# A change to a kernel

A Trainium2 kernel in raw Bass. Each change is traced through the code before it is run; then its result is given, and at the end why.

## The inputs

From the reference program:

~~~python
D_MODEL = 1024
BATCH = 1
SEQ = 256
DEPTH = 1
GDN_HEAD_K = 128
GDN_HEAD_V = 128
GDN_HEADS = D_MODEL // GDN_HEAD_V
GDN_CONV = 4
GDN_CHUNK = 64
GDN_QK_DIM = GDN_HEADS * GDN_HEAD_K
GDN_V_DIM = GDN_HEADS * GDN_HEAD_V
GDN_CONV_DIM = 2 * GDN_QK_DIM + GDN_V_DIM
ATT_HEAD_DIM = 128
ATT_HEADS = D_MODEL // ATT_HEAD_DIM
ATT_KV_HEADS = 2
ATT_Q_DIM = ATT_HEADS * ATT_HEAD_DIM
ATT_KV_DIM = ATT_KV_HEADS * ATT_HEAD_DIM
IDX_HEADS = 8
IDX_DIM = 64
TOPK_MAX = 256
Q_BLOCK = 128
ROPE_THETA = 500000.0
ROPE_FRACTION = 4
D_FF = 4 * D_MODEL
EPS = 1e-6
IN_SPLITS = (GDN_CONV_DIM, GDN_V_DIM, GDN_HEADS, GDN_HEADS,
             ATT_Q_DIM, ATT_KV_DIM, ATT_KV_DIM,
             IDX_HEADS * IDX_DIM, IDX_DIM, IDX_HEADS,
             D_MODEL, D_MODEL)
IN_PROJ_DIM = (GDN_CONV_DIM + GDN_V_DIM + 2 * GDN_HEADS + ATT_Q_DIM + 2 * ATT_KV_DIM
               + IDX_HEADS * IDX_DIM + IDX_DIM + IDX_HEADS + 2 * D_MODEL)
CHUNK = 64
HEAD_DIM = 64
N_RET_HEADS = 8
def setup_inputs(seed=0):
    out = dict(first_inputs(seed))
    for name, value in second_inputs(seed + 1).items():
        if name != "x":
            out[name + "_2"] = value
    return out
def setup_inputs(seed=0):
    import zlib
    import numpy as np
    out = dict(_drawn_inputs(seed))
    spreads = {}
    factors = {'gdn_norm_g': 7.23,
     'q_norm_g': 8.0,
     'k_norm_g': 8.0,
     'norm_mlp_g': 2.917,
     'g_mix_2': 4.637,
     'g_ret_out_2': 8.0,
     'g_fox_q_2': 8.0,
     'g_fox_k_2': 8.0,
     'g_xattn_2': 8.0,
     'g_mem_2': 8.0,
     'g_xq_2': 8.0,
     'g_xk_2': 8.0,
     'g_ffn_2': 15.438}
    for name, (base, spread) in spreads.items():
        noise = np.random.default_rng([zlib.crc32(name.encode()), seed]).standard_normal(out[name].shape)
        drawn = base * np.exp(spread * noise) if base else spread * noise
        out[name] = __import__('jax').numpy.asarray(drawn.astype(out[name].dtype))
    for name, factor in factors.items():
        out[name] = (out[name] * factor).astype(out[name].dtype)
    return out
~~~

## The kernel

This version passes the check below. Parts that the changes do not touch are left out, as marked.

~~~python
from contextlib import ExitStack
import concourse.bass as bass
from concourse import mybir
F32 = mybir.dt.float32
F32R = mybir.dt.float32r
ALU = mybir.AluOpType
ACT = mybir.ActivationFunctionType
AX_X = mybir.AxisListType.X
P = 128
SEQ = 256
NT = SEQ // P
D = 1024
# ... lines 13 to 29 left out
C_ID, C_ONES, C_CUM, C_ZERO, C_TRI, C_TRIX, C_NEG, C_LEV = 0, 128, 256, 384, 512, 640, 768, 896
# ... lines 31 to 76 left out
def build(nc, x_in, norm_mix_g, w_in, conv_w, a_log, dt_bias, gdn_norm_g, q_norm_g, k_norm_g, w_out,
# ... lines 78 to 81 left out
    with ctx:
# ... lines 83 to 85 left out
        def sem(name):
            if name not in named:
                named[name] = ctx.enter_context(nc.semaphore(name))
            return named[name]
# ... lines 90 to 100 left out
        B_GB = segment("gate_b", win, 7256, [512] * 2)
        B_Z = segment("z", win, 3072, [512] * 2)
        B_GA = segment("gate_a", win, 6232, [512] * 2)
# ... lines 104 to 133 left out
        ident = cst[:, C_ID:C_ID + P]
        junk = sb("junk", [P, D], mybir.dt.bfloat16)
        G = [[ctx.enter_context(nc.psum_tensor(f"gemm{s}{t}", [P, NCOL], F32)) for t in range(NT)] for s in range(2)]
        M = [ctx.enter_context(nc.psum_tensor(f"mixbank{i}", [P, NCOL], F32)) for i in range(4)]
        NORMS = dict(mix=0, mlp=1, mix2=2, xattn=3, mem=4, ffn=5)
        MIXER = 24800
        a1 = ExitStack()
        ar = sb("mix1", [P, MIXER], F32, a1)
# ... lines 142 to 156 left out
        def view(base, at, *shape):
            n = 1
            for s in shape:
                n *= s
            v = base[:, at:at + n]
            if len(shape) == 1:
                return v
            names = "abcd"[:len(shape)]
            return v.rearrange(f"p ({' '.join(names)}) -> p {' '.join(names)}", **dict(zip(names, shape)))
        def spread(ap, axis, n):
            v = ap.unsqueeze(axis)
            shape = list(v.shape)
            shape[axis] = n
            return v.to_broadcast(shape)
        PA = view(ar, 0, NT, A_W)
        PQ = view(ar, 4272, NT, 3072)
        ZG = view(ar, 10416, NT, D)
        OA = view(ar, 12464, NT, 8, 128)
        TMP = view(ar, 14512, 2, NCOL)
        YT = view(ar, 15536, 24, SEQ)
        hidden_rows, conv_rows = ar[:, 4272:4400], ar[:, 4400:4528]
        SQ = view(ar, 15536, NT, 10, 128)
        qT = view(ar, 15536, 8, SEQ)
        kT = view(ar, 17584, 2, SEQ)
        iqT = view(ar, 18096, 4, SEQ)
        ikT = view(ar, 19120, SEQ)
        IKD = view(ar, 19376, NT, 2, 64)
        SC = view(ar, 19632, NT, SEQ)
        BIAS = view(ar, 20144, NT, SEQ)
        RT = view(ar, 20656, 4, NT * 160)
        RTI = view(ar, 21936, 4, NT * 72)
        RL = view(ar, 22512, 8, SEQ)
        LM = view(ar, 20656, 2, NCOL)
        PTS = view(ar, 22512, 2, NCOL)
        GU = view(ar, 0, 16, P)
# ... lines 192 to 211 stand in the diff
        HRS, QRS = st(24, 2), st(26, 2)
        SSA, RNA = st(28, 20), st(48, 20)
# ... lines 214 to 224 stand in the diff
        MHALF = st(540, 64)
        FL = st(608, 16).rearrange("p (t h) -> p t h", t=2)
        SSF, RNF = SSK, RQK
        SSX, RNX = st(28, 8), st(48, 16)
        XSC = st(68, 8)
        MU, VAR, RSTD = GA_, BT, EG
        RS5H, RS5Q = st(624, 2), st(626, 2)
# ... lines 232 to 238 left out
        rqT = view(ar2, T0, 4, SEQ)
        rkT = view(ar2, T0 + 1024, 4, SEQ)
# ... lines 241 to 246 left out
        qaT = view(ar2, T0, 8, SEQ)
        kaT = view(ar2, T0 + 2048, 8, SEQ)
# ... lines 249 to 254 left out
        xqT = view(ar2, T0, 8, SEQ)
        xkT = view(ar2, T0 + 2048, 8, SEQ)
# ... lines 257 to 317 left out
        def _(pe):
            act_w = (s_hi, s_lo)
            def mm(b, i=None, stat=act_w, turned=None, hidden=None, quarters=None):
                blk = blocks[b]
                pairs = range(blk["kt"] // 2) if quarters is None else quarters
                if b >= 2 and pairs[0] == 0:
                    pe.wait_ge(sem("ev0"), at(b - 1, 2, i))
                    pe.wait_ge(sem("ev1"), at(b - 1, 2, i))
                for pair in pairs:
                    c = 2 * pair // CK
                    n = blk["chunk0"] + c
                    kn, width = chunk_shape(b, c)
                    if 2 * pair == CK * c:
                        pe.wait_ge(sem("split_lo_pool" if pool_chunk(b, c) else "split_lo"), at(low_parts(b, c), 4, i))
                    if turned is not None:
                        pe.wait_ge(sem("turn_lo"), turned - KT // 2 + pair + 1)
                    if hidden is not None:
                        pe.wait_ge(sem(hidden), pair + 1)
                    early = b in EARLY and 2 * pair == blk["kt"] - 2
                    tiles = [(kt, t) for kt in (2 * pair, 2 * pair + 1) for t in range(NT)]
                    for kt, t in sorted(tiles, key=lambda tile: tile[1]) if early else tiles:
                        o = G[b % 2][t][:, 0:width]
                        hi, lo = (s[:, kt, P * t:P * t + P] for s in stat)
                        wh, wl = (s[:, n % SLOTS, kt - CK * c, 0:width] for s in (w_hi, w_lo))
                        nc.tensor.matmul(o, hi, wh, start=kt == 0, stop=False)
                        nc.tensor.matmul(o, hi, wl, start=False, stop=False)
                        last = nc.tensor.matmul(o, lo, wh, start=False, stop=kt == blk["kt"] - 1)
                        if early and t == 0 and kt == blk["kt"] - 1:
                            last.then_inc(sem("first_tile"), 1)
                    if kt == CK * c + kn - 1:
                        last.then_inc(sem("mm_done"), 1)
# ... lines 349 to 359 left out
            nc.tensor.transpose(M[0][:, 0:8], hidden_rows[0:8, :], ident[0:8, 0:8]).then_inc(sem("vec_pe"), 1)
# ... lines 361 to 364 left out
            nc.tensor.transpose(M[0][:, 128:224], conv_rows[0:96, :], ident[0:96, 0:96]).then_inc(sem("vec_pe"), 1)
# ... lines 366 to 388 left out
            for t in range(NT):
                for par in (0, 1) if t == 0 else (1, 0):
                    for q in range(4):
                        bank = par if t == 0 else 2 * par + q // 2
# ... lines 393 to 460 left out
            pe.wait_ge(sem("ev0"), B_Q + 6)
# ... lines 462 to 464 left out
            nc.tensor.matmul(M[2][:, 16:32], cst[:, C_ONES:C_ONES + P], GA_, start=True, stop=True).then_inc(sem("gdn_gc"), 1)
            def conv_in(e):
# ... lines 467 to 470 left out
                for j in range(2):
                    for t in range(NT):
                        c = P * (2 * e + j)
                        last = nc.tensor.transpose(M[e % 3][:, (2 * j + t) * P:(2 * j + t + 1) * P], PQ[:, t, c:c + P], ident)
                last.then_inc(sem("conv_pe"), 1)
            def conv_back(e):
# ... lines 477 to 481 left out
                else:
                    pe.wait_ge(sem("gdn_vb"), e - 8)
                for j in range(2):
                    for t in range(NT):
                        last = nc.tensor.transpose(M[3][:, (2 * j + t) * P:(2 * j + t + 1) * P], YT[:, 2 * e + j, P * t:P * t + P], ident)
# ... lines 487 to 493 left out
                src = GU[:, 4 * u:4 * u + 4, :].rearrange("p a b -> p (a b)")
                nc.tensor.matmul(M[u % 2][:, :], cst[:, C_ONES:C_ONES + P], src, start=True, stop=True).then_inc(sem("gdn_bc"), 1)
            for e in range(15):
                if e < 12:
# ... lines 498 to 508 stand in the diff
                elif u == 1:
# ... lines 510 to 535 stand in the diff
                    last = nc.tensor.matmul(o, lhsT[:, 4 * u + q, :], blocks_of(rhs[:, 4 * u + q, :], lv, odd), start=True, stop=True)
# ... lines 537 to 551 stand in the diff
                        pe.wait_ge(sem("inv_xt"), u + 1)
                    unit(u, PS, XT, lv, 1).then_inc(sem("inv_tp"), 1)
                if lv < LEVELS - 1:
                    for u in range(4):
                        pe.wait_ge(sem("inv_xt"), 4 * lv + u + 1)
                        for q in range(4):
                            last = nc.tensor.transpose(M[u][:, P * q:P * q + P], XT[:, 4 * u + q, :], ident)
                        last.then_inc(sem("inv_xp"), 1)
            pe.wait_ge(sem("inv_xt"), 4 * LEVELS)
            for half in range(2):
                for q in range(4):
# ... lines 563 to 568 stand in the diff
                    last = nc.tensor.matmul(M[2 + half][:, P * q:P * q + P], XT[:, h, :], VB[:, 0, h, :], start=True, stop=True)
                last.then_inc(sem("gdn_u"), 1)
            mm(B_GA + 1, quarters=[0])
            for half in range(2):
                pe.wait_ge(sem("gdn_uc"), half + 1)
                for q in range(4):
                    h = 4 * half + q
                    last = nc.tensor.matmul(M[2 + half][:, P * q:P * q + P], KD[:, h, :], UV[:, 0, h, :], start=True, stop=True)
                last.then_inc(sem("st_kv"), 1)
            for half in range(2):
                pe.wait_ge(sem("gdn_wc"), half + 1)
                for q in range(4):
                    h = 4 * half + q
                    last = nc.tensor.matmul(M[half][:, P * q:P * q + P], QK[:, h, :], UV[:, 0, h, :], start=True, stop=True)
                last.then_inc(sem("o_pe"), 1)
            for half in range(2):
                pe.wait_ge(sem("st_new"), half + 1)
                for q in range(4):
                    h = 4 * half + q
                    nc.tensor.matmul(M[2 + half][:, P * q:P * q + P], XT[:, 8 + h, :], VB[:, 1, h, :], start=True, stop=False)
                    last = nc.tensor.matmul(M[2 + half][:, P * q:P * q + P], WT[:, h, :], ST[:, h, :], start=False, stop=True)
                last.then_inc(sem("st_ws"), 1)
            for half in range(2):
                pe.wait_ge(sem("o_copied"), half + 1)
                for q in range(4):
                    h = 4 * half + q
                    last = nc.tensor.matmul(M[half][:, P * q:P * q + P], YT[:, h, P:2 * P], ST[:, h, :], start=True, stop=True)
                last.then_inc(sem("o_pe"), 1)
            for half in range(2):
                pe.wait_ge(sem("st_v"), half + 1)
                for q in range(4):
                    h = 4 * half + q
                    last = nc.tensor.matmul(M[2 + half][:, P * q:P * q + P], QK[:, 8 + h, :], UV[:, 1, h, :], start=True, stop=True)
# ... lines 602 to 607 left out
            turn(xtile, lambda q: [("ev0", B_O + 1 + q // 2), ("ev1", B_O + 1 + q // 2), ("turn_lo", 8)])
            def hidden(b, i=None):
                pe.wait_ge(sem("hid_sq"), at(b + 1, 2, i))
                for q in range(2):
                    bank = M[2 * (b % 2) + q]
# ... lines 613 to 634 left out
            turn(xtile, lambda q: [("ev0", B_DN + 1 + q // 2), ("ev1", B_DN + 1 + q // 2), ("hid_lo", 16)])
# ... lines 636 to 708 left out
            turn(xtile, lambda q: [("ev0", B_O2 + 1 + q // 2), ("ev1", B_O2 + 1 + q // 2), ("turn_lo", 24)])
# ... lines 710 to 713 left out
                        pe.wait_ge(sem("ev0"), B_XQ + 1 + (e - 4) // 2)
# ... lines 715 to 740 left out
            turn(xtile, lambda q: [("ev0", B_XO + 1 + q // 2), ("ev1", B_XO + 1 + q // 2), ("turn_lo", 32)])
# ... lines 742 to 768 left out
        def _(act):
            seen = {}
            def sig(ins, name):
                seen[name] = seen.get(name, 0) + 1
                ins.then_inc(sem(name), 1)
            def own(name):
                act.wait_ge(sem(name), seen[name])
            def split(b, c, i=None):
                n = blocks[b]["chunk0"] + c
                kn, width = chunk_shape(b, c)
                act.wait_ge(sem(f"loaded{n % SLOTS}"), at(16 * (n // SLOTS + 1), 16, i))
                nc.scalar.activation(w_hi[:, n % SLOTS, 0:kn, 0:width], raw[:, n % SLOTS, 0:kn, 0:width], ACT.Copy)\
                    .then_inc(sem("split_hi"), 1)
# ... lines 782 to 789 left out
            def project(b, dst, scale, i=None):
                mm_finished(b, i)
                nc.scalar.activation(dst, G[b % 2][0][:, 0:blocks[b]["n"]], ACT.Copy, scale=scale).then_inc(sem("ev0"), 1)
# ... lines 793 to 808 left out
            act.dma_start(ident, consts[:, C_ID:C_ID + P]).then_inc(sem("ident_in"), 16)
# ... lines 810 to 823 left out
            act.wait_ge(sem("ev0"), 5)
# ... lines 825 to 851 left out
            for n, (bank, h0) in enumerate(((2, 1), (3, 5), (0, 0), (1, 4))):
                act.wait_ge(sem("scores"), 3 + n)
                nc.scalar.activation(RL[:, h0:h0 + 3:2, :], M[bank].rearrange("p (a b) -> p a b", a=2), ACT.Relu).then_inc(sem("relu"), 1)
# ... lines 855 to 888 left out
            nc.scalar.activation(EG, GC[:, 0:16], ACT.Exp)
            nc.scalar.activation(ED, GC[:, 16:32], ACT.Exp).then_inc(sem("gdn_e"), 1)
            act.wait_ge(sem("stat_ss"), 2)
            def taken_back(e):
                act.wait_ge(sem("back_pe"), e + 1)
                if e >= 2:
                    act.wait_ge(sem("back_act"), e - 1)
                bank = M[3]
                for j in range(2):
                    for t in range(NT):
                        n = 2 * j + t
                        c = 16 * (e // 4) + 8 * t + 2 * (e % 4) + j
                        ins = nc.scalar.activation(junk[:, P * (4 * (e % 2) + n):][:, 0:P], bank[:, P * n:P * n + P], ACT.Square, accum_out=SSK[:, c:c + 1])
                if e >= 4:
                    h = 2 * (e % 4)
                    ins = nc.scalar.activation(KN[:, :, h:h + 2, :].rearrange("p t j d -> p j t d"), bank.rearrange("p (j t d) -> p j t d", j=2, t=2), ACT.Copy)
                ins.then_inc(sem("back_act"), 1)
            for e in range(13):
                if e < 12:
                    act.wait_ge(sem("conv_pe"), e + 1)
                    for j in range(2):
# ... lines 910 to 921 stand in the diff
                        gate(b, G[b % 2][t][:, :], t, HRS[:, t:t + 1]).then_inc(sem("gb_tanh"), 1)
                if e in (1, 2, 5, 6, 9, 10):
                    split(B_GB + 1 + e // 4, (e - 1) % 4)
                if e == 12:
                    for t in range(NT):
                        sig(gate(B_Z, ZG[:, t, 0:NCOL], t, HRS[:, t:t + 1]), "z_tanh")
                    begin(B_Z + 1)
            for u in range(4):
                act.wait_ge(sem("gdn_dm"), u + 1)
# ... lines 931 to 939 stand in the diff
                    act.wait_ge(sem("inv_p"), 4 * lv + u + 1)
                    nc.scalar.activation(blocks_of(PS[:, 4 * u:4 * u + 4, :], lv, 0), half_bank(M[u], lv), ACT.Copy).then_inc(sem("inv_pc"), 1)
                if lv < LEVELS - 1:
                    for u in range(4):
                        act.wait_ge(sem("inv_xp"), 4 * (lv - 1) + u + 1)
                        new = blocks_of(M[u].rearrange("p (a b) -> p a b", a=4), lv, 0)
                        nc.scalar.activation(blocks_of(XI[:, 4 * u:4 * u + 4, :], lv, 0), new, ACT.Copy).then_inc(sem("inv_x"), 1)
                        if lv == 4 and u < 2:
                            gate(B_GA, TMP[:, u], u, HRS[:, u:u + 1], []).then_inc(sem(f"ev{u}"), 1)
            for half in range(2):
                if half == 0:
                    begin(B_GA + 1)
                act.wait_ge(sem("gdn_w"), half + 1)
                nc.scalar.activation(WT[:, 4 * half:4 * half + 4, :], M[half].rearrange("p (a b) -> p a b", a=4), ACT.Copy, scale=-1.0).then_inc(sem("gdn_wc"), 1)
            for half in range(2):
                act.wait_ge(sem("st_kv"), half + 1)
                nc.scalar.activation(ST[:, 4 * half:4 * half + 4, :], M[2 + half].rearrange("p (a b) -> p a b", a=4), ACT.Copy).then_inc(sem("st_new"), 1)
            def output_squares(t):
                for h in range(8):
                    ins = nc.scalar.activation(junk[:, P * h:P * h + P], O1[:, t, h, :], ACT.Square, accum_out=SSO[:, 8 * t + h:8 * t + h + 1])
                ins.then_inc(sem("o_sq"), 1)
            for half in range(2):
                act.wait_ge(sem("o_pe"), half + 1)
                sig(nc.scalar.activation(O1[:, 0, 4 * half:4 * half + 4, :], M[half].rearrange("p (a b) -> p a b", a=4), ACT.Copy), "o_copied")
# ... lines 964 to 969 left out
            for t in range(NT):
                gate(B_GA + 1, TMP[:, t], t, HRS[:, t:t + 1], [("gate_used", 1)]).then_inc(sem(f"ev{t}"), 1)
# ... lines 972 to 976 left out
            act.wait_ge(sem("ev0"), B_UP)
            act.wait_ge(sem("ev1"), B_UP)
            squares(1, x)
            def square_hidden(b, i=None):
                for t in range(NT):
                    act.wait_ge(sem(f"ev{t}"), at(B_UP + b + 1, 2, i))
# ... lines 983 to 1003 left out
            act.wait_ge(sem("ev0"), B_2)
# ... lines 1005 to 1014 left out
            for e, dst in ((0, rqT[:, 0:2, :]), (2, rkT[:, 0:2, :])):
                act.wait_ge(sem("retT"), e + 1)
                nc.scalar.activation(dst, M[e].rearrange("p (a b) -> p a b", a=2), ACT.Copy).then_inc(sem("ret_act"), 1)
# ... lines 1018 to 1021 left out
            act.wait_ge(sem("ev0"), B_2 + 6)
# ... lines 1023 to 1029 left out
            for t in range(NT):
                act.wait_ge(sem("ret_o"), t + 1)
                nc.scalar.activation(MG2[:, t, 0:NCOL], M[2 + t][:, :], ACT.Copy).then_inc(sem("ret_oc"), 1)
# ... lines 1033 to 1036 left out
            act.wait_ge(sem("ev0"), B_2 + 4)
# ... lines 1038 to 1050 left out
            for e in range(0, 8, 2):
                act.wait_ge(sem("foxT_pe"), e + 1)
                dst = (qaT if e < 4 else kaT)[0:66, 2 * (e % 4):2 * (e % 4) + 2, :]
                nc.scalar.activation(dst, M[e % 4][0:66, :].rearrange("p (a b) -> p a b", a=2), ACT.Copy).then_inc(sem("foxT_act"), 1)
# ... lines 1055 to 1065 left out
            act.wait_ge(sem("ev0"), B_O2)
# ... lines 1067 to 1070 left out
            act.wait_ge(sem("ev0"), B_XQ)
# ... lines 1072 to 1074 left out
            for k in range(2):
                begin(B_XQ + k)
                project(B_XQ + k, XQ[:, 0, NCOL * k:NCOL * k + NCOL], RS[:, 8:9])
                act.wait_ge(sem("ev0"), B_XQ + k + 1)
# ... lines 1079 to 1088 left out
                for e in (4 * k, 4 * k + 2):
                    act.wait_ge(sem("xT_pe"), e + 1)
                    dst = (xkT if e < 4 else xqT)[:, 2 * (e % 4):2 * (e % 4) + 2, :]
                    nc.scalar.activation(dst, M[e % 4].rearrange("p (a b) -> p a b", a=2), ACT.Copy).then_inc(sem("xT_act"), 1)
# ... lines 1093 to 1099 left out
            act.wait_ge(sem("ev0"), B_GU)
# ... lines 1101 to 1103 left out
            def gate_tanh(p, i=None):
# ... lines 1105 to 1107 left out
                for t in range(NT):
                    if i is not None or p > 0:
                        act.wait_ge(sem(f"ev{t}"), at(b - 1, 2, i))
                    nc.scalar.activation(sg2[:, 0, t, 0:n], G[b % 2][t][:, 0:n], ACT.Tanh, scale=RS5H[:, t:t + 1]).then_inc(sem("gate_tanh"), 1)
            def scale_hidden(p, i=None):
                n = blocks[B_GU + 2 * p]["n"]
                for t in range(NT):
                    act.wait_ge(sem(f"ev{t}"), at(B_GU + 2 * p + 2, 2, i))
# ... lines 1116 to 1147 left out
        def _(dve):
            seen = {}
            V = nc.vector
            def sig(ins, name):
                seen[name] = seen.get(name, 0) + 1
                ins.then_inc(sem(name), 1)
            def link(ins):
                sig(ins, "dve_step")
                dve.wait_ge(sem("dve_step"), seen["dve_step"])
            def split(b, c, i=None):
                if pool_chunk(b, c):
                    return
                n = blocks[b]["chunk0"] + c
                kn, width = chunk_shape(b, c)
                dve.wait_ge(sem("split_hi"), at(n + 1, 4, i))
                s = n % SLOTS
                V.tensor_tensor(w_lo[:, s, 0:kn, 0:width], raw[:, s, 0:kn, 0:width], w_hi[:, s, 0:kn, 0:width].bitcast(F32), ALU.subtract)\
                    .then_inc(sem("split_lo"), 1)
# ... lines 1166 to 1176 left out
            def residual(b, half, last=False):
                for t in range(NT):
# ... lines 1179 to 1184 left out
                    ins.then_inc(sem("x_final") if last else sem(f"ev{t}"), 1)
# ... lines 1186 to 1224 left out
            dve.wait_ge(sem("ev0"), 5)
# ... lines 1226 to 1239 left out
            for t in range(NT):
                ins = V.tensor_tensor(heads[:, t], heads[:, t], spread(RNA[:, 10 * t:10 * t + 10], 2, P), ALU.mult)
            link(ins)
            for t in range(NT):
                V.tensor_tensor(heads[:, t, 0:8], heads[:, t, 0:8], spread(vec[:, V_QG:V_QG + P], 1, 8), ALU.mult)
                ins = V.tensor_tensor(heads[:, t, 8:10], heads[:, t, 8:10], spread(vec[:, V_KG:V_KG + P], 1, 2), ALU.mult)
            link(ins)
            ca, sa = (spread(cst[:, C_ROPE_A + 32 * k:C_ROPE_A + 32 * k + 32].rearrange("p (t d) -> p t d", t=2), 2, 10) for k in range(2))
            prods = [RT[:, k].rearrange("p (t h d) -> p t h d", t=2, h=10) for k in range(4)]
            sig(rotate(heads[:, :, :, 0:16], heads[:, :, :, 16:32], ca, sa, prods, V, link), "att_rot")
            begin(B_Q + 1)
            project(B_Q + 1, PQ[:, 1, NCOL:2 * NCOL], RS[:, 1:2])
            for t in range(NT):
# ... lines 1253 to 1255 left out
                for h in range(1, 8):
# ... lines 1257 to 1259 left out
                    elif t == 0:
                        sig(ins, "acc")
                        dve.wait_ge(sem("acc"), 1)
                    else:
                        link(ins)
                diag = SC[:, t, P * t:P * t + P]
                link(V.tensor_tensor(diag, diag, cst[:, C_TRIX:C_TRIX + P], ALU.add))
# ... lines 1267 to 1273 stand in the diff
                                   spread(SP[:, 40:48], 1, 2), ALU.mult, ALU.mult).then_inc(sem("gdn_g"), 1)
            project(B_Q + 2, PQ[:, 1, NCOL * 2:NCOL * 3], RS[:, 1:2])
            for e, dst in ((4, qT[:, 0:2, :]), (6, qT[:, 4:6, :])):
                dve.wait_ge(sem("attT_pe"), e + 1)
                V.tensor_copy(dst, M[e % 4].rearrange("p (a b) -> p a b", a=2)).then_inc(sem("attT_dve"), 1)
# ... lines 1279 to 1297 left out
            def attention(work, scale, width, mask, lm, pts, dst):
# ... lines 1299 to 1323 left out
                def normed(k):
# ... lines 1325 to 1329 left out
                    V.tensor_tensor(dst(t, hs), M[3][:, 0:width * len(hs)].rearrange("p (a b) -> p a b", b=width),
                                    spread(RSUM[:, a:a + len(hs)], 2, width), ALU.mult).then_inc(sem("att_norm"), 1)
# ... lines 1332 to 1347 left out
            def silu(e):
                dve.wait_ge(sem("conv_tanh"), e + 1)
                y = YT[:, 2 * e:2 * e + 2, :]
                sig(V.scalar_tensor_tensor(y, M[e % 3].rearrange("p (a b) -> p a b", a=2), 1.0, y, ALU.add, ALU.mult), "gdn_y")
            def z_block(b, half):
                for t in range(NT):
                    dve.wait_ge(sem("z_tanh"), 2 * half + t + 1)
                    cols = ZG[:, t, NCOL * half:NCOL * half + NCOL]
                    V.scalar_tensor_tensor(cols, cols, 1.0, G[b % 2][t][:, :], ALU.add, ALU.mult).then_inc(sem(f"ev{t}"), 1)
            def decays(u):
                dve.wait_ge(sem("gdn_bc"), u + 1)
                for q in range(4):
                    n = 4 * u + q
                    ins = V.scalar_tensor_tensor(DM[:, n, :], M[u % 2][:, P * q:P * q + P], GC[:, n:n + 1], cst[:, C_NEG:C_NEG + P], ALU.subtract, ALU.add)
                ins.then_inc(sem("gdn_dm"), 1)
            dve.wait_ge(sem("gdn_gc"), 1)
            sig(V.tensor_copy(GC, M[2][:, 0:32]), "gdn_gcc")
            dve.wait_ge(sem("gdn_gcc"), 1)
            sig(V.tensor_tensor(GC[:, 16:32], GC[:, 16:32], GC[:, 0:16], ALU.subtract), "gdn_gcc")
            oa = OA.rearrange("p t h d -> p t (h d)")
            for e in range(16):
                if e < 12:
                    dve.wait_ge(sem("conv_act"), e + 1)
                    for tap in range(1, 4):
                        for j in range(2):
                            ct = 2 * e + j
                            y = YT[:, ct, tap:SEQ]
                            ins = V.scalar_tensor_tensor(y, M[e % 3][:, SEQ * j:SEQ * j + SEQ - tap], cw[:, 3 - tap, ct:ct + 1], y, ALU.mult, ALU.add)
                        if tap < 3:
                            link(ins)
                    sig(ins, "conv_dve")
                if 1 <= e <= 12:
                    silu(e - 1)
# ... lines 1381 to 1389 stand in the diff
                    for t in range(NT):
                        dve.wait_ge(sem("gb_tanh"), 2 * (b - B_GB) + t + 1)
                        V.scalar_tensor_tensor(oa[:, t, cols], G[b % 2][t][:, :], 1.0, oa[:, t, cols], ALU.add, ALU.mult).then_inc(sem(f"ev{t}"), 1)
                if e == 12:
                    z_block(B_Z, 0)
                    dve.wait_ge(sem("back_act"), 8)
                    V.tensor_scalar(SSK, SSK, 0.25, EPS, ALU.mult, ALU.add).then_inc(sem("gdn_ms"), 1)
                if 12 <= e < 14:
# ... lines 1398 to 1437 stand in the diff
                for t in range(NT):
                    dve.wait_ge(sem(f"ev{t}"), b + 1)
                    ins = V.scalar_tensor_tensor(ZG[:, t, cols], TMP[:, t], 1.0, ZG[:, t, cols], ALU.add, ALU.mult)
                sig(ins, "gate_used")
            for lv in range(1, LEVELS):
                for u in range(4):
                    n = slice(4 * u, 4 * u + 4)
                    dve.wait_ge(sem("inv_tp"), 4 * (lv - 1) + u + 1)
                    odd = blocks_of(XT[:, n, :], lv, 1)
# ... lines 1447 to 1452 stand in the diff
                    gate_a(B_GA, 0)
# ... lines 1454 to 1463 stand in the diff
                link(V.tensor_tensor(SSO[:, c], SSO[:, c], FSQ[:, c], ALU.mult))
                V.tensor_scalar(SSO[:, c], SSO[:, c], EPS, None, ALU.add).then_inc(sem("o_ms"), 1)
            def output_factors(t):
                c = slice(8 * t, 8 * t + 8)
                dve.wait_ge(sem("o_rs"), t + 1)
                link(V.tensor_tensor(RSO[:, c], RSO[:, c], FQ[:, c], ALU.mult))
                link(V.tensor_tensor(O1[:, t], O1[:, t], spread(RSO[:, c], 2, P), ALU.mult))
            def times_z(t):
                o = O1[:, t].rearrange("p h d -> p (h d)")
                link(V.tensor_tensor(o, o, ZG[:, t], ALU.mult))
            output_norm(0)
            for half in range(2):
                hh = slice(4 * half, 4 * half + 4)
                dve.wait_ge(sem("o_pe"), 3 + half)
                ins = V.tensor_tensor(O1[:, 1, hh, :], M[half].rearrange("p (a b) -> p a b", a=4), spread(EG[:, 8 + 4 * half:12 + 4 * half], 2, P), ALU.mult)
            link(ins)
            for half in range(2):
                hh = slice(4 * half, 4 * half + 4)
                dve.wait_ge(sem("o_pe"), 5 + half)
                sig(V.tensor_tensor(O1[:, 1, hh, :], M[2 + half].rearrange("p (a b) -> p a b", a=4), O1[:, 1, hh, :], ALU.add), "o_raw")
# ... lines 1484 to 1488 left out
            halves = [(slice(NCOL * n, NCOL * n + NCOL), O1[:, :, 4 * n:4 * n + 4, :].rearrange("p t h d -> p t (h d)")) for n in range(2)]
            cols, o = halves[0]
            sig(V.scalar_tensor_tensor(o, oa[:, :, cols], 0.5, o, ALU.mult, ALU.add), "o_done")
            cols, o = halves[1]
            for t in range(NT):
                dve.wait_ge(sem(f"ev{t}"), B_GA + 2)
# ... lines 1495 to 1507 left out
            def relu(b, i=None):
                mm_finished(B_UP + b, i)
                for t in range(NT):
                    if i is not None or b >= 2:
                        dve.wait_ge(sem("hid_pe"), at(2 * (b - 2) + 2, 4, i))
                    V.tensor_scalar(hid[:, b % 2, t], G[(B_UP + b) % 2][t][:, :], RS[:, 2 + t:3 + t], 0.0, ALU.mult, ALU.max).then_inc(sem(f"ev{t}"), 1)
# ... lines 1514 to 1547 left out
                    dve.wait_ge(sem("ev0"), B_2 + 2)
# ... lines 1549 to 1587 left out
            dve.wait_ge(sem("ev0"), B_2 + 8)
# ... lines 1589 to 1694 left out
            def gate_mul(p, i=None):
                b = B_GU + 2 * p
                n = blocks[b]["n"]
                for t in range(NT):
                    dve.wait_ge(sem("gate_tanh"), at(2 * p + t + 1, 2, i))
                    V.scalar_tensor_tensor(sg2[:, 1, t, 0:n], sg2[:, 0, t, 0:n], 1.0, G[b % 2][t][:, 0:n], ALU.add, ALU.mult).then_inc(sem(f"ev{t}"), 1)
            def up_mul(p, i=None):
# ... lines 1702 to 1704 left out
                for t in range(NT):
                    dve.wait_ge(sem(f"ev{t}"), at(b, 2, i))
                    if i is not None or p > 0:
                        dve.wait_ge(sem("hid2_pe"), at(2 * p, 2, i))
                    V.tensor_tensor(hid2[:, t, 0:n], sg2[:, 1, t, 0:n], G[b % 2][t][:, 0:n], ALU.mult).then_inc(sem(f"ev{t}"), 1)
# ... lines 1710 to 1741 left out
        def _(pool):
            def split(b, c):
                n = blocks[b]["chunk0"] + c
                kn, width = chunk_shape(b, c)
                pool.wait_ge(sem("split_hi"), n + 1)
                s = n % SLOTS
                pool.tensor_tensor(w_lo[:, s, 0:kn, 0:width], raw[:, s, 0:kn, 0:width], w_hi[:, s, 0:kn, 0:width].bitcast(F32), ALU.subtract)\
                    .then_inc(sem("split_lo_pool"), 1)
# ... lines 1750 to 1767 left out
            pool.wait_ge(sem("ev0"), 5)
            pool.wait_ge(sem("ev1"), 5)
            idx = PA[:, :, IQ:IW].rearrange("p t (h d) -> p t h d", d=64)
            ci, si = (spread(cst[:, C_ROPE_I + 16 * k:C_ROPE_I + 16 * k + 16].rearrange("p (t d) -> p t d", t=2), 2, 9) for k in range(2))
# ... lines 1772 to 1787 left out
            for b in range(B_Q + 2, B_GB + 1):
                split(b, 1)
            pool.wait_ge(sem("gdn_g"), 1)
            pool.wait_ge(sem("att_norm"), 6)
            split(B_GB + 1, 0)
            split(B_GB + 1, 1)
            pool.tensor_tensor(GU, spread(GA_, 2, P), spread(cst[:, C_CUM:C_CUM + P], 1, 16), ALU.mult).then_inc(sem("gdn_gu"), 1)
            for b in (B_Z, B_Z + 1):
                for c in range(2):
# ... lines 1797 to 1810 stand in the diff
                        if lv == 1:
                            pool.wait_ge(sem("inv_xt"), u + 1)
                    n = slice(4 * u, 4 * u + 4)
                    parts = [LT[:, n, :], AT[:, n, :], spread(cst[:, C_LEV + P * lv:C_LEV + P * lv + P], 1, 4)]
# ... lines 1815 to 1820 stand in the diff
            norm_power(2)
            power(RNF, SSF, 32, "fox_ms", 1, "fox_rn")
            norm_power(3)
            power(RSTD, VAR, 16, "ret_ms", 1, "ret_rs")
            power(RNX[:, 0:8], SSX, 8, "x_ms", 1, "x_rn")
# ... lines 1826 to 1828 left out
            split(B_D2, 1)
# ... lines 1830 to 1832 left out
def kernel(**inputs):
# ... lines 1834 to 1844 left out
    args.append(nc.dram_tensor("out_0_dram", (1, SEQ, D), _mybir.dt.float32, kind="ExternalOutput").ap())
# ... lines 1846 to 1848 left out
~~~

## The check

Each version is built for the chip and then run in the instruction-level simulator with its race detector on. The run must end, and the outputs must be finite and agree with the reference within bounds. A version can fail by a data race, a semaphore race, a deadlock, NaN or inf, wrong values, a read of memory that it has not written, or a refusal by the build. The simulator fills memory that was never written with NaN and refuses most reads of bytes that still belong to an earlier tile.

## Change 1, to the kernel above

~~~diff
--- before.py
+++ after.py
@@ -192,20 +192,18 @@
         DM = view(ar, 2048, 16, P)
         KN = view(ar, 4272, NT, 8, P)
         VB = view(ar, 6320, NT, 8, P)
-        KB = view(ar, 8368, NT, 8, P)
-        KBT = view(ar, 19632, 8, SEQ)
         KD = view(ar, 21680, 8, P)
         KBG = view(ar, 22704, 8, P)
         AT = view(ar, 0, 16, P)
-        QK = view(ar, 4272, 16, P)
+        QK = view(ar, 8368, 16, P)
         LT = view(ar, 19632, 16, P)
         XT = view(ar, 17584, 16, P)
-        XI = view(ar, 8368, 16, P)
+        XI = view(ar, 4272, 16, P)
         PS = view(ar, 2048, 16, P)
         WT = view(ar, 19632, 8, P)
         UV = view(ar, 2048, NT, 8, P)
         ST = view(ar, 0, 8, P)
-        O1 = view(ar, 8368, NT, 8, P)
+        O1 = view(ar, 4272, NT, 8, P)
         def st(at, n):
             return sm[:, at:at + n]
         SS, RS = st(0, 12), st(12, 12)
@@ -214,11 +212,12 @@
         IWS = st(68, 16)
         MX8 = st(84, 16)
         NEGM, SUMS, RSUM = st(100, 32), st(132, 32), st(164, 32)
-        GA_, BT, HBT = st(196, 16), st(212, 16), st(516, 16)
+        GA_, BT = st(196, 16), st(212, 16)
         SP = st(228, 48)
         GC = st(276, 32)
         EG, ED = st(340, 16), st(356, 16)
         KDF, BRK = st(372, 8), st(404, 16)
+        RNE, VRK = st(308, 16), st(324, 16)
         SSK, RQK = st(420, 32), st(452, 32)
         SSO, RSO = st(484, 16), st(500, 16)
         FSQ, FQ = SP[:, 0:16], SP[:, 16:32]
@@ -498,11 +497,16 @@
                     conv_in(e)
                 elif e < 14:
                     decay_rows(e - 12)
+                mm(B_GB + e // 4, quarters=[e % 4])
                 if e >= 3:
                     conv_back(e - 3)
-                mm(B_GB + e // 4, quarters=[e % 4])
             decay_rows(2)
             decay_rows(3)
+            def key_products(u, other, name):
+                for q in range(4):
+                    h, tok = 4 * (u % 2) + q, slice(P * (u // 2), P * (u // 2) + P)
+                    last = nc.tensor.matmul(M[(u + 2) % 4][:, P * q:P * q + P], YT[:, 8 + h, tok], YT[:, other + h, tok], start=True, stop=True)
+                last.then_inc(sem(name), 1)
             for u in range(4):
                 if u == 0:
                     pe.wait_ge(sem("gdn_y"), 12)
@@ -510,26 +514,12 @@
                     pe.wait_ge(sem("gdn_vb"), 4)
                 else:
                     pe.wait_ge(sem("gdn_dm"), 1 + u)
-                for q in range(4):
-                    h, tok = 4 * (u % 2) + q, slice(P * (u // 2), P * (u // 2) + P)
-                    last = nc.tensor.matmul(M[(u + 2) % 4][:, P * q:P * q + P], YT[:, 8 + h, tok], YT[:, h, tok], start=True, stop=True)
-                last.then_inc(sem("gdn_kq"), 1)
+                key_products(u, 8, "gdn_kk")
             mm(B_Z + 1, quarters=[3])
+            for u in range(4):
+                pe.wait_ge(sem("gdn_at"), u + 1)
+                key_products(u, 0, "gdn_kq")
             mm(B_GA, quarters=[0])
-            pe.wait_ge(sem("gdn_kb"), 2)
-            for e in range(4):
-                pe.wait_ge(sem("gdn_qk"), e + 1)
-                for j in range(2):
-                    for t in range(NT):
-                        last = nc.tensor.transpose(M[(e + 2) % 4][:, (2 * j + t) * P:(2 * j + t + 1) * P], KB[:, t, 2 * e + j, :], ident)
-                last.then_inc(sem("gdn_ktT"), 1)
-            pe.wait_ge(sem("gdn_kt"), 4)
-            for u in range(4):
-                for q in range(4):
-                    h, tok = 4 * (u % 2) + q, slice(P * (u // 2), P * (u // 2) + P)
-                    last = nc.tensor.matmul(M[u][:, P * q:P * q + P], YT[:, 8 + h, tok], KBT[:, h, tok], start=True, stop=True)
-                last.then_inc(sem("gdn_kk"), 1)
-            mm(B_GA, quarters=[1, 2])
             def unit(u, lhsT, rhs, lv, odd):
                 for q in range(4):
                     o = M[u][:, 64 * q:64 * q + 64].rearrange("p (m h) -> p m h", h=1 << lv)
@@ -537,15 +527,18 @@
                 return last
             for u in range(4):
                 pe.wait_ge(sem("inv_lt"), u + 1)
+                pe.wait_ge(sem("gdn_qk"), (u + 2) % 4 + 1)
                 for q in range(4):
                     last = nc.tensor.transpose(M[u][:, P * q:P * q + P], LT[:, 4 * u + q, :], ident)
                 last.then_inc(sem("inv_p"), 1)
-            mm(B_GA, quarters=[3])
+            mm(B_GA, quarters=[1, 2])
             for lv in range(1, LEVELS):
                 for u in range(4):
                     pe.wait_ge(sem("inv_lt"), 4 * lv + u + 1)
                     pe.wait_ge(sem("inv_x"), 4 * (lv - 1) + u + 1)
                     unit(u, LT, XI, lv, 0).then_inc(sem("inv_p"), 1)
+                if lv == 1:
+                    mm(B_GA, quarters=[3])
                 for u in range(4):
                     pe.wait_ge(sem("inv_pc"), 4 * (lv - 1) + u + 1)
                     if lv == 1:
@@ -563,6 +556,7 @@
                     h = 4 * half + q
                     last = nc.tensor.matmul(M[half][:, P * q:P * q + P], KBG[:, h, :], XT[:, 8 + h, :], start=True, stop=True)
                 last.then_inc(sem("gdn_w"), 1)
+            pe.wait_ge(sem("gdn_vs"), 2)
             for half in range(2):
                 for q in range(4):
                     h = 4 * half + q
@@ -910,12 +904,12 @@
                         ct = 2 * e + j
                         ins = nc.scalar.activation(YT[:, ct, :], M[e % 3][:, SEQ * j:SEQ * j + SEQ], ACT.Copy, scale=cw[:, 3, ct:ct + 1])
                     ins.then_inc(sem("conv_act"), 1)
+                if 4 <= e < 12:
+                    taken_back(e - 4)
                 if e >= 1:
                     act.wait_ge(sem("conv_dve"), e)
                     bank = M[(e - 1) % 3].rearrange("p (a b) -> p a b", a=2)
                     nc.scalar.activation(bank, YT[:, 2 * e - 2:2 * e, :], ACT.Tanh, scale=0.5).then_inc(sem("conv_tanh"), 1)
-                if 4 <= e < 12:
-                    taken_back(e - 4)
                 if e in (4, 8):
                     b = B_GB + (e == 8)
                     for t in range(NT):
@@ -931,9 +925,6 @@
                 nc.scalar.activation(DM[:, 4 * u:4 * u + 4, :], DM[:, 4 * u:4 * u + 4, :], ACT.Exp).then_inc(sem("gdn_dme"), 1)
             for t in range(NT):
                 sig(gate(B_Z + 1, ZG[:, t, NCOL:D], t, HRS[:, t:t + 1]), "z_tanh")
-            for e in range(4):
-                act.wait_ge(sem("gdn_ktT"), e + 1)
-                nc.scalar.activation(KBT[:, 2 * e:2 * e + 2, :], M[(e + 2) % 4].rearrange("p (a b) -> p a b", a=2), ACT.Copy).then_inc(sem("gdn_kt"), 1)
             begin(B_GA)
             for lv in range(1, LEVELS):
                 for u in range(4):
@@ -1267,7 +1258,6 @@
             begin(B_Q + 2)
             dve.wait_ge(sem("b_tanh"), 1)
             link(V.tensor_scalar(BT, BT, 0.5, 0.5, ALU.mult, ALU.add))
-            V.tensor_scalar(HBT, BT, 0.5, None, ALU.mult)
             dve.wait_ge(sem("g_ln"), 1)
             link(V.tensor_tensor(GA_, GA_, SP[:, 16:32], ALU.add))
             V.scalar_tensor_tensor(GA_.rearrange("p (t h) -> p t h", t=2), GA_.rearrange("p (t h) -> p t h", t=2), -1.0,
@@ -1381,9 +1371,7 @@
                 if e >= 12:
                     dve.wait_ge(sem("back_pe"), e - 3)
                     h = 2 * (e - 12)
-                    f = HBT.rearrange("p (t h) -> p h t", t=2)[:, h:h + 2, :]
-                    sig(V.tensor_tensor(VB[:, :, h:h + 2, :].rearrange("p t j d -> p j t d"), M[3].rearrange("p (j t d) -> p j t d", j=2, t=2),
-                                        spread(f, 3, P), ALU.mult), "gdn_vb")
+                    sig(V.tensor_copy(VB[:, :, h:h + 2, :].rearrange("p t j d -> p j t d"), M[3].rearrange("p (j t d) -> p j t d", j=2, t=2)), "gdn_vb")
                 if e in (5, 9):
                     b = B_GB + (e == 9)
                     cols = slice(NCOL * (e == 9), NCOL * (e == 9) + NCOL)
@@ -1398,40 +1386,40 @@
                     decays(e - 12)
             decays(2)
             decays(3)
-            split(B_GA, 0)
             dve.wait_ge(sem("gdn_rq"), 1)
             dve.wait_ge(sem("gdn_e"), 1)
+            link(V.tensor_tensor(VRK, SSK[:, 16:32], RQK[:, 16:32], ALU.mult))
             link(V.tensor_scalar(RQK, RQK, 0.5, None, ALU.mult))
             V.tensor_tensor(KDF, RQK[:, 16:24], ED[:, 0:8], ALU.mult).then_inc(sem("gdn_kdf"), 1)
             link(V.tensor_tensor(BRK, RQK[:, 16:32], BT, ALU.mult))
-            for t in range(NT):
-                V.tensor_tensor(KB[:, t], KN[:, t], spread(BRK[:, 8 * t:8 * t + 8], 2, P), ALU.mult).then_inc(sem("gdn_kb"), 1)
+            link(V.tensor_tensor(RNE, RQK[:, 16:32], BRK, ALU.mult))
+            def decayed(dst, u, factors, name):
+                bank = M[(u + 2) % 4]
+                dve.wait_ge(sem("gdn_dme"), u + 1)
+                for q in range(4):
+                    n = 4 * u + q
+                    ins = V.scalar_tensor_tensor(dst[:, n, :], bank[:, P * q:P * q + P], factors[:, n:n + 1], DM[:, n, :], ALU.mult, ALU.mult)
+                ins.then_inc(sem(name), 1)
+            for u in range(4):
+                dve.wait_ge(sem("gdn_kk"), u + 1)
+                decayed(AT, u, RNE, "gdn_at")
+            split(B_GA, 0)
             link(V.tensor_scalar(RQK[:, 0:16], RQK[:, 0:16], P ** -0.5, None, ALU.mult))
             V.scalar_tensor_tensor(FSQ, RQK[:, 0:16], 1 / P, RQK[:, 0:16], ALU.mult, ALU.mult)
             link(V.tensor_tensor(FQ.rearrange("p (t h) -> p t h", t=2), RQK[:, 0:16].rearrange("p (t h) -> p t h", t=2), spread(QRS, 2, 8), ALU.mult))
-            def decayed(dst, bank, u, name):
-                for q in range(4):
-                    n = 4 * u + q
-                    ins = V.scalar_tensor_tensor(dst[:, n, :], bank[:, P * q:P * q + P], RQK[:, 16 + n:17 + n], DM[:, n, :], ALU.mult, ALU.mult)
-                ins.then_inc(sem(name), 1)
-            dve.wait_ge(sem("gdn_kd"), 1)
-            dve.wait_ge(sem("gdn_kb"), 2)
             for u in range(4):
                 dve.wait_ge(sem("gdn_kq"), u + 1)
-                dve.wait_ge(sem("gdn_dme"), u + 1)
-                decayed(QK, M[(u + 2) % 4], u, "gdn_qk")
-            z_block(B_Z + 1, 1)
+                decayed(QK, u, RQK[:, 16:32], "gdn_qk")
             split(B_GA, 1)
-            for u in range(4):
-                dve.wait_ge(sem("gdn_kk"), u + 1)
-                decayed(AT, M[u], u, "gdn_at")
             eye = spread(ident, 1, 4)
+            dve.wait_ge(sem("gdn_kd"), 1)
             dve.wait_ge(sem("gdn_kbg"), 1)
             for u in range(4):
                 n = slice(4 * u, 4 * u + 4)
                 dve.wait_ge(sem("inv_p"), u + 1)
                 V.tensor_tensor(XI[:, n, :], eye, M[u].rearrange("p (a b) -> p a b", a=4), ALU.subtract).then_inc(sem("inv_x"), 1)
                 V.tensor_tensor(XT[:, n, :], eye, LT[:, n, :], ALU.subtract).then_inc(sem("inv_xt"), 1)
+            z_block(B_Z + 1, 1)
             begin(B_GA)
             def gate_a(b, half):
                 cols = slice(NCOL * half, NCOL * half + NCOL)
@@ -1447,6 +1435,8 @@
                     V.scalar_tensor_tensor(odd, half_bank(M[u], lv), cst[:, C_EVEN + lv:C_EVEN + lv + 1], odd, ALU.mult, ALU.add)\
                         .then_inc(sem("inv_xt"), 1)
                 if lv == 1:
+                    for t in range(NT):
+                        dve.wait_ge(sem(f"ev{t}"), B_Z + 2)
                     zg = ZG.rearrange("p t (h d) -> p (t h) d", d=P)
                     link(V.tensor_tensor(zg, zg, spread(vec[:, V_GN:V_GN + P], 1, 16), ALU.mult))
                 if lv == 5:
@@ -1454,10 +1444,12 @@
             begin(B_GA + 1)
             for half in range(2):
                 dve.wait_ge(sem("gdn_u"), half + 1)
-                V.tensor_copy(UV[:, 0, 4 * half:4 * half + 4, :], M[2 + half].rearrange("p (a b) -> p a b", a=4)).then_inc(sem("gdn_uc"), 1)
+                V.tensor_tensor(UV[:, 0, 4 * half:4 * half + 4, :], M[2 + half].rearrange("p (a b) -> p a b", a=4),
+                                spread(BRK[:, 4 * half:4 * half + 4], 2, P), ALU.mult).then_inc(sem("gdn_uc"), 1)
             for half in range(2):
                 dve.wait_ge(sem("st_ws"), half + 1)
-                V.tensor_copy(UV[:, 1, 4 * half:4 * half + 4, :], M[2 + half].rearrange("p (a b) -> p a b", a=4)).then_inc(sem("st_v"), 1)
+                V.tensor_tensor(UV[:, 1, 4 * half:4 * half + 4, :], M[2 + half].rearrange("p (a b) -> p a b", a=4),
+                                spread(BRK[:, 8 + 4 * half:12 + 4 * half], 2, P), ALU.mult).then_inc(sem("st_v"), 1)
             def output_norm(t):
                 c = slice(8 * t, 8 * t + 8)
                 dve.wait_ge(sem("o_sq"), t + 1)
@@ -1797,14 +1789,13 @@
                     split(b, c)
             power(RQK, SSK, 32, "gdn_ms", 1, "gdn_rq")
             pool.wait_ge(sem("gdn_y"), 12)
+            pool.wait_ge(sem("gdn_e"), 1)
+            pool.tensor_tensor(KBG, KN[:, 1], spread(EG[:, 8:16], 2, P), ALU.mult).then_inc(sem("gdn_kbg"), 1)
             pool.wait_ge(sem("gdn_kdf"), 1)
             pool.tensor_tensor(KD, KN[:, 0], spread(KDF, 2, P), ALU.mult).then_inc(sem("gdn_kd"), 1)
-            pool.wait_ge(sem("gdn_kb"), 2)
-            pool.tensor_tensor(KBG, KB[:, 1], spread(EG[:, 8:16], 2, P), ALU.mult).then_inc(sem("gdn_kbg"), 1)
             for lv in range(LEVELS):
                 for u in range(4):
                     if lv == 0:
-                        pool.wait_ge(sem("gdn_kk"), 4)
                         pool.wait_ge(sem("gdn_at"), u + 1)
                     else:
                         pool.wait_ge(sem("inv_p"), 4 * (lv - 1) + u + 1)
@@ -1815,6 +1806,10 @@
                     if lv > 0:
                         parts = [blocks_of(v, lv, 1) for v in parts]
                     pool.tensor_tensor(*parts, ALU.mult).then_inc(sem("inv_lt"), 1)
+                if lv == 0:
+                    pool.wait_ge(sem("gdn_vb"), 4)
+                    for t in range(NT):
+                        pool.tensor_tensor(VB[:, t], VB[:, t], spread(VRK[:, 8 * t:8 * t + 8], 2, P), ALU.mult).then_inc(sem("gdn_vs"), 1)
             for t in range(NT):
                 power(RSO[:, 8 * t:8 * t + 8], SSO[:, 8 * t:8 * t + 8], 8, "o_ms", t + 1, "o_rs")
             norm_power(1)
~~~

### Trace

1. The hunks, in order.
 - Views: KB and KBT go. QK moves from 4272 to 8368, XI from 8368 to 4272, O1 from 8368 to 4272.
 - Stats: HBT goes. RNE takes 308..323 and VRK takes 324..339 of `sm`.
 - PE loop: `mm(B_GB + e // 4, ...)` now precedes `conv_back(e - 3)`.
 - PE: k·k products (`gdn_kk`) come first, then k·q (`gdn_kq`), both in M[(u+2)%4]. The KB transposes go.
 - PE: the `inv_p` transposes gain a `gdn_qk` wait. B_GA quarters 1, 2 and 3 move later. `gdn_vs` is awaited before the U matmuls.
 - ACT: `taken_back` precedes tanh. The KBT copies go.
 - DVE: VB becomes a plain copy. VRK, RNE, AT, QK, the splits and `z_block(B_Z + 1, 1)` are reordered. An ev wait is added at lv 1. UV is scaled by BRK.
 - Pool: KBG comes from KN. The `gdn_kk` wait goes. VB is scaled by VRK after level 0.

2. Algebra. Let r be the halved RQK for k, b be BT, and n = r·b = BRK. The old AT[j,i] was r_j (k_j·k_i) n_i DM. The new factor is per partition j: RNE_j = r_j n_j. With N = diag(n), the new matrix is A' = N⁻¹AN, so its inverse is T' = N⁻¹TN. The wanted U = T(b·y/2) equals N·T'·(y/(2r)). VRK is SSK times the unhalved RQK, which is sqrt(SSK) = 1/(2r), because the `link(V.tensor_tensor(VRK, ...))` stands before the halving. VB·VRK is then y/(2r), and the BRK factor on UV is N.

3. Is the second token tile equally consistent? Old KBG was k·n·EG, and N⁻¹ removes n, giving k·EG. The new `pool.tensor_tensor(KBG, KN[:, 1], spread(EG[:, 8:16], 2, P), ALU.mult)` is that. WT·ST accumulates beside XT·VB in one bank, and BRK[:, 8 + 4*half ...] multiplies the sum. Both terms need exactly N. KD and QK keep their formulas. No division by b appears, so a small b creates no infinity.

4. Indices. For u=0, q=0: h=0, tok 0..127, n=0. For u=2, q=3: h=3, second tile, n=11 = 8·1+3. SSK's k column is 16+8t+h, so RQK[:,16:32] is ordered 8t+h, as are BRK, RNE and VRK. `factors[:, n:n + 1]` picks the right one. The last, u=3 q=3, is n=15, inside 16 columns. In `sm`, GC ends at 308 and EG starts at 340, so the two new vectors exactly fill the gap among the printed views.

5. DVE read-after-write. The Trainium skill (VectorE: DVE Perf Modes) says the drain does not protect a dependent small operand. VRK, halved RQK, BRK and RNE are each wrapped in `link`, and KDF reads the linked RQK. The later RQK scaling touches 0:16 only, while QK uses 16:32. Closed by the links.

6. Buffer reuse.
 - QK occupies 8368..10415, formerly PQ[:,1] columns 1024..3071. DVE writes it after `gdn_kq`, when PE has passed every `conv_in`. O1 no longer overlaps QK, and o_pe and the later QK[:, 8 + h] read it undisturbed.
 - XI occupies 4272..6319, which is KN. The readers of KN are KBG and KD on Pool, and DVE waits `gdn_kd` and `gdn_kbg` immediately before the XI loop.
 - O1 over XI: ACT's first write waits `o_pe`, and PE issues that after all level matmuls.
 - XT lies over YT's k rows 17584..19631. The last reader is `gdn_kq` u=3, which DVE awaited in the QK loop.
 - LT lies over the v rows. Their last reader is conv_back(11), awaited by DVE before `gdn_vb` 4, hence before `gdn_at`. Kk and kq read only rows below 19632, so dropping Pool's `gdn_kk` wait costs nothing.
 - AT at 0 lies over GU. Its first write waits `gdn_kk` 1, behind decay_rows(3) on PE.

7. PSUM banks. Kk u=0 writes M[2] after `gdn_y` 12. U=1 writes M[3] after `gdn_vb` 4. U=2 and u=3 write M[0] and M[1] after `gdn_dm` 3 and 4. Kq u overwrites the same bank after `gdn_at` u+1. Transposes write M[0] after `gdn_qk` 3, M[1] after 4, M[2] after 1, M[3] after 2. This matches (u+2)%4, since M[0] was kq u=2's bank. The first level's units wait `inv_x`. All are ordered.

8. KN and EG on Pool. KBG reads KN before any KB signal exists now. `power(..., "gdn_ms", ...)` precedes it, and `gdn_ms` follows DVE's `back_act` 8, so all k tiles are written. EG is covered by the new `gdn_e` wait. The power body is left out, but its semaphore argument is the one DVE raises.

9. VB. DVE writes it (`gdn_vb` 4), Pool scales it in place after that wait, and VRK is visible through `gdn_at` 4. PE waits `gdn_vs` 2 before the first read, and VB[:,1] is read later still. Each Q7 core handles its own partitions, so no Pool cross-core read arises.

10. Could the PE reorder deadlock? At e=8, mm(B_Z, quarter 0) needs B_GB evacuated, done by DVE at e=5 with ACT's gate at e=4. That gate needs quarter 3 (PE e=3) and taken_back(0), fed by conv_back(0) at PE e=3. At e=12, B_Z+1 needs DVE e=9, ACT e=8 and the ACT split at e=9. ACT e=9 needs conv_back(5) at PE e=8. At DVE e=12, back_pe 9 comes from PE e=11. ACT e=11 needs conv_back(7) at PE e=10. No wait points to a later PE trip, and what one needs of the same trip, `conv_in(e)` or `decay_rows(e - 12)`, stands earlier in it.

11. Later progress. PE order is kk, B_Z+1 quarter 3, kq, B_GA quarter 0, transposes, quarters 1–2. DVE order is AT, split 0, QK, split 1, XI/XT. Quarter 0 needs split 0, issued after AT only. Quarter 2 needs split 1, issued before `inv_p` is awaited. Quarter 3 follows the lv 1 units, which need `inv_x` and Pool's `inv_lt`, neither behind DVE's z_block or begin(B_GA). The body of `begin` is left out, but even a wait there for all of B_GA would be met.

12. Are the ev increments still ordered? DVE's z_block raises ev to B_Z+2, and ACT raises it next at lv 4. ACT reaches that after `inv_xp` of level 3, behind DVE's `inv_xt`, itself behind z_block and the new ev wait at lv 1. No other increment can meet that wait. PE's B_GA+1 wait for ev ≥ B_GA comes after all levels. The zg multiply reads both ZG halves only after the ev waits.

13. Operand legality. DVE's tensor_copy and the BRK multiplies take one PSUM input. Pool touches SBUF only. Shapes are [P,8,P] and [P,4,P] on both sides. Hidden lines using KB, KBT or HBT cannot be checked.

14. Weighing. No fault was found. The riskiest access is XI written over KN, closed by `dve.wait_ge(sem("gdn_kbg"), 1)` with the `gdn_kd` wait. Second is the rescaled inverse, closed by VRK being taken before the halving. The forecast is a pass, with residual risk in left-out lines and in rounding of the rescaled system.

Verdict before the run: it passes the check (chance of passing: 88 in 100).

### Result

The version passed the check. It also gave the right result on a Trainium2 chip.

## Why change 1 passed

A near version failed with a data race:

~~~text
RaceCondition: Single-core race (core 0)
READ(mix1) without proper synchronization with prior op WRITE(mix1) which is DVE instruction #341, but this READ is only synchronized with DVE instructions through #340.
Prior Instruction I-6928 : DVE TensorScalarPtr wait:S[z_tanh]>=3 out=[dt.float32@mix1_set+10928:[[24800, 128], [1, 512]]] in=[dt.float32@mix1_set+10928:[[24800, 128], [1, 512]], 1, dt.float32@gemm00_set:[[512, 128], [1, 512]]] op0=AluOpType.add reverse0=False op1=AluOpType.mult reverse1=False apply_transpose=False is_tensor_scalar_addr=False is_scalar_tensor_tensor=True is_tensor_tensor_scan=False negate_second_output=False  update:S[ev0]++1
[cut]
~~~

From that version to this one:

~~~diff
--- before.py
+++ after.py
@@ -1436,4 +1436,6 @@
                         .then_inc(sem("inv_xt"), 1)
                 if lv == 1:
+                    for t in range(NT):
+                        dve.wait_ge(sem(f"ev{t}"), B_Z + 2)
                     zg = ZG.rearrange("p t (h d) -> p (t h) d", d=P)
                     link(V.tensor_tensor(zg, zg, spread(vec[:, V_GN:V_GN + P], 1, 16), ALU.mult))
~~~

The easiest place to break is the read of `ZG` at level 1. `z_block(B_Z + 1, 1)` now stands after the loop that raises `inv_x` and `inv_xt`. The following `inv_tp` waits depend, through PE, on no DVE signal later than those, so they say nothing about the later `z_block` writes. The new `dve.wait_ge(sem(f"ev{t}"), B_Z + 2)`, run for both t, orders the in-place `zg` multiply after both writes.

The near version lacks only this wait. Its message names a DVE write at offset 10928, which is 10416 + 512, or `ZG[:, 0, 512:]`. That write waits `z_tanh` 3 and raises `ev0`, and the unordered read is synchronised only through DVE #340, one before the write #341. The message does not print the reader; it is likely the `zg` multiply.

In the kernel before the change, `z_block` preceded the `AT`, `XI` and `XT` writes. An `inv_tp` wait then implied a DVE signal later than the `ZG` writes. The rule comes from the message and from the Trainium skill's VectorE page: the DRAIN does not make a same-engine read-after-write safe. The rescaling also holds in the code: `VRK` is taken before `RQK` is halved, and `BRK` restores the factor on both `UV` halves.

The trace in hindsight. The forecast was right. Step 12 decided it, by tying the `zg` multiply to the new ev waits, although step 14 ranked `XI` over `KN` as the riskiest access instead.

Step 6 is false at "O1 no longer overlaps QK": before the change `QK` began at 4272 and `O1` at 8368, each 2048 long, so they never overlapped. Step 12's "after `inv_xp` of level 3" is true but weaker than the code: ACT at lv 4 waits for 4·3 + 1 = 13 before the first gate, and PE raises 13 to 16 at level 4. Step 13's list of shapes leaves out the `VB` copy, which is [P,2,2,P] on both sides. None of this changes the conclusion.

Steps 8 and 11 leaned on the left-out bodies of `power` and `begin`, and step 13 left open hidden uses of the removed names. The passing run settles those doubts, and the rounding doubt for the inputs checked.

To carry over. When a DVE write is moved past the instructions whose signals came back through another engine, check whether a later DVE read of those bytes still has a wait that implies the write. If it does not, look for a wait on the write's own semaphore.
